# A change to a kernel

A Trainium2 kernel in raw Bass. Each change is traced through the code before it is run; then its result is given, and at the end why.

## The inputs

From the reference program:

~~~python
D_MODEL = 2048
BATCH = 1
SEQ = 256
DEPTH = 2
GRID_W = 64
HEAD_DIM = 128
A_HEADS = 8
A_KV_HEADS = 2
B_HEADS = 4
B_Q_LORA = 512
B_KV_LORA = 256
B_NOPE = 128
B_ROPE = 64
B_V = 128
C_HEADS = 4
WIN_ROWS = 8
WIN_COLS = 16
D_MIX = A_HEADS * HEAD_DIM + B_HEADS * B_V + C_HEADS * HEAD_DIM
Q_BLOCK = 128
ROPE_THETA = 10000.0
NORM_EPS = 1e-6
IN_SPLITS = (
    A_HEADS * HEAD_DIM,
    A_KV_HEADS * HEAD_DIM,
    A_KV_HEADS * HEAD_DIM,
    A_HEADS * HEAD_DIM,
    B_Q_LORA,
    B_KV_LORA,
    B_ROPE,
    B_HEADS * B_V,
    C_HEADS * HEAD_DIM,
    C_HEADS * HEAD_DIM,
    C_HEADS * HEAD_DIM,
    C_HEADS * HEAD_DIM,
)
D_IN = sum(IN_SPLITS)
DEPTH_2 = 1
MIX_WIDTH = D_MODEL
NSA_HEAD_DIM = 64
NSA_HEADS = (MIX_WIDTH // 2) // NSA_HEAD_DIM
NSA_KV_HEADS = max(1, NSA_HEADS // 4)
NSA_GROUP = NSA_HEADS // NSA_KV_HEADS
NSA_WIDTH = NSA_HEADS * NSA_HEAD_DIM
NSA_KV_WIDTH = NSA_KV_HEADS * NSA_HEAD_DIM
CMP_LEN = 32
CMP_STRIDE = 16
CMP_HIDDEN = 128
EPS = 1e-6
def setup_inputs(seed=0):
    out = dict(first_inputs(seed))
    for name, value in second_inputs(seed + 1).items():
        if name != "x":
            out[name + "_2"] = value
    return out
def setup_inputs(seed=0):
    import zlib
    import numpy as np
    out = dict(_drawn_inputs(seed))
    spreads = {}
    factors = {'b_q_norm': 2.673,
     'b_ada_2': 7.85,
     'g_norm_mix_2': 8.0,
     'g_norm_ffn_2': 26.553,
     'g_norm_final_2': 8.058,
     'cmp_pe_k_2': 8.0,
     'cmp_pe_v_2': 43.693,
     'cmp_k_w1_2': 3.299,
     'cmp_k_w2_2': 3.147,
     'g_nsa_out_2': 64.0,
     'g_ret_out_2': 8.0,
     'peer_u_2': 2.669}
    for name, (base, spread) in spreads.items():
        noise = np.random.default_rng([zlib.crc32(name.encode()), seed]).standard_normal(out[name].shape)
        drawn = base * np.exp(spread * noise) if base else spread * noise
        out[name] = __import__('jax').numpy.asarray(drawn.astype(out[name].dtype))
    for name, factor in factors.items():
        out[name] = (out[name] * factor).astype(out[name].dtype)
    return out
~~~

## The kernel

This version passes the check below. Parts that the changes do not touch are left out, as marked.

~~~python
from contextlib import ExitStack
import numpy as np
import concourse.bass as bass
from concourse import mybir
P = 128
F32 = mybir.dt.float32
F32R = mybir.dt.float32r
BF16 = mybir.dt.bfloat16
U32 = mybir.dt.uint32
ALU = mybir.AluOpType
ACT = mybir.ActivationFunctionType
AX = mybir.AxisListType.X
SEQ, DM = 256, 2048
# ... lines 14 to 16 left out
HD = 128
# ... lines 18 to 20 left out
NSA_HEADS, NSA_D = 16, 64
CMP_LEN, CMP_STRIDE = 32, 16
NCMP = (SEQ - CMP_LEN) // CMP_STRIDE + 1
RET_HEADS = 8
PEER_HEADS, KEYS, TOPK = 8, 128, 16
PAIRS = PEER_HEADS * TOPK
MODS = 6
R = 4
# ... lines 29 to 38 left out
PARTS = 4
PART = KEYS // PARTS
PART_G = PART // R
# ... lines 42 to 46 left out
BATCH = 8
assert SEQ // BATCH == PART
ADA_CG = MODS * DM // 512
ADA_H = KD // 2
ADA_TM, ADA_FM, ADA_WO = 3, 2, 2
ADA_LAYER = ADA_TM + ADA_FM + ADA_WO
ADA_TM2, ADA_FM2, ADA_WO2 = 3, 5, 2
A_TM2 = LAYERS * ADA_LAYER
A_FM2 = A_TM2 + ADA_TM2
A_WO2 = A_FM2 + ADA_FM2
assert A_WO2 + ADA_WO2 == ADA_CG
ADA_UNIT = DM // 2
ADA_UNITS = ADA_CG * ADA_H
MOD_CUTS = (0, 4 * A_TM2, 4 * A_WO2, 4 * ADA_CG)
A_Q, A_K, A_V, B_CQ, C_V, B_CKV, B_KR, TM_W = 0, 1024, 1280, 1536, 2048, 2560, 2816, 3072
QK_HEADS = 10
GATE_CHUNKS = 16
C_Q, C_K, FM_C = 16, 20, 24
V_S, V_W, V_R, TM2_W = 0, 256, 512, 1536
NQ, KC, VC, KS, KW, RQ, RK, RG, FM2_C = 0, 8, 10, 12, 14, 16, 24, 32, 40
NGATE = 3 * NSA_HEADS
SMALL = {}
_at = 0
for _name, _n in (("ident", P), ("one", 1), ("pow", 32), ("g_pre", 4 * KD), ("b_qn", 2 * 4), ("b_kvn", 2 * 2),
                  ("b_ada", MODS * KD), ("iota", P)):
    SMALL[_name] = (_at, _n)
    _at += _n
SMALL_W = _at
CONST1 = {}
_at = 0
for _name, _n in (("cos", T * 128), ("sin", T * 128), ("cos_b", T * 64), ("sin_b", T * 64),
                  ("g_qk", LAYERS * 2 * 128), ("nbr", SEQ)):
    CONST1[_name] = (_at, _n)
    _at += _n
CONST1_W = _at
CONST2 = {}
_at = 0
for _name, _n in (("dist", 3 * P), ("cmp_bias", NSA_HEADS * T * NCMP), ("w_gate", KD * NGATE), ("row_ok", T),
                  ("w2k", P), ("w2v", NSA_D), ("pe", 2 * CMP_LEN), ("g_nsa", 8), ("g_ret", 8)):
    CONST2[_name] = (_at, _n)
    _at += _n
CONST2_W = _at
DECAY_W = RET_HEADS * 3 * P
SLOPES = np.exp2(-8.0 * (np.arange(NSA_HEADS, dtype=np.float32) + 1.0) / NSA_HEADS).astype(np.float32)
def nsa_chunk(h):
    g, r = h // 4, h % 4
    return (g // 2) * 4 + r, g % 2
class Steps:
    def __init__(self, eng, sem):
        self.eng, self.sem, self.base, self.n = eng, sem, 0, 0
    def region(self, base):
        self.base, self.n = base, 0
    def __call__(self, ins):
        ins.then_inc(self.sem, 1)
        self.n += 1
# ... lines 102 to 108 stand in the diff
GATE_PARTS = 3
TOKEN_COLS = 128
def block(nc, stream, ada, cond, small, const1, const2, decays, keys, nbr_bias, g_post, g_final, x, out):
    ctx = ExitStack()
    def sb(name, shape, dt=F32):
        return ctx.enter_context(nc.sbuf_tensor(name, shape, dt))
    def sem(name):
        return ctx.enter_context(nc.semaphore(name))
    with ctx:
        X = sb("X", [P, T, DM])
        ring = sb("ring", [P, R, UNIT])
        aring = sb("aring", [P, 2, ADA_UNIT])
        SM = sb("SM", [P, SMALL_W])
        mod = sb("mod", [P, MODS * KD])
        mod_parts = sb("mod_parts", [P, ADA_UNITS])
        gsc = sb("gsc", [P, 2, KD])
        stat = sb("stat", [P, 384])
        with ExitStack() as before_experts:
            BIG = before_experts.enter_context(nc.sbuf_tensor("BIG", [P, 2 * PART * SEQ + ACTS], F32))
        pairs = []
# ... lines 129 to 141 stand in the diff
        wh, wl = sb("wh", [P, 2, UNIT], F32R), sb("wl", [P, 2, UNIT], F32R)
        act_e = [sb("act0", [P, PART, SEQ]), sb("act1", [P, PART, SEQ])]
        ps = ctx.enter_context(nc.psum_tensor("ps", [P, 8, 512], F32))
        def area(at, *dims, buf=BIG):
            n = int(np.prod(dims))
            v = buf[:, at:at + n]
            if len(dims) == 1:
                return v
            names = "abcd"[:len(dims)]
            spec = "p (" + " ".join(names) + ") -> p " + " ".join(names)
            return v.rearrange(spec, **dict(zip(names, dims)))
        def small_of(name, *dims):
            at, n = SMALL[name]
            return area(at, *(dims or (n,)), buf=SM)
        ident, one, power = small_of("ident"), small_of("one"), small_of("pow")
        g_pre = small_of("g_pre", 4, KD)
        g_cq, g_ckv = small_of("b_qn", 2, 4), small_of("b_kvn", 2, 2)
        Xn = area(ACTS, T, DM)
        hT = area(ACTS + 6144, KD, SEQ)
        Y = area(ACTS, T, DM)
        crow = area(256, 2, ADA_UNIT)
        PT = area(ACTS, T, TM_W)
        PF = area(ACTS + 6144, FM_C, SEQ)
        OT = PF[:, 0:KD, :]
        ROT, C1 = ACTS + 12288, ACTS + 14848
        rot1, rot2 = area(ROT, QK_HEADS, HD), area(ROT + 1280, QK_HEADS, HD)
        junk = [area(ROT + 1280, 512), area(ROT, 512)]
        krot = area(0, 2, T, 64)
        qkT = area(WH, QK_HEADS, SEQ)
        cqT, ckvT = area(WH + 2560, 4, SEQ), area(WH + 3584, 2, SEQ)
        qnT, qpT = area(WL, 4, SEQ), area(WL + 1024, 4, SEQ)
        knT, kpT = area(WL + 2048, 4, SEQ), area(WL + 3072, SEQ)
        prob, probT = area(HH, 4, T, SEQ), area(HH + 2048, 4, T, SEQ)
        nbias = area(HH + 4096, 4, T, SEQ)
        vB = area(HH + 6144, T, 512)
        qpe, qpe2 = area(HH + 7168, T, 4, 64), area(HH + 7680, T, 4, 64)
        gpost = area(ACTS + 6144 + KD * SEQ, DM)
        lsquares = area(ROT, T, 512)
        def c1(name, *dims):
            at, n = CONST1[name]
            return area(C1 + at, *(dims or (n,)))
        PT2 = area(ACTS, T, TM2_W)
        PF2 = area(ACTS + 3072, FM2_C, SEQ)
        C2 = ACTS + 13312
        KCZ = C2 + CONST2_W
        kcz = area(KCZ, 4, 16)
        hid = area(KCZ + 64, 2, 64)
        vcmp = area(KCZ + 192, 4, NSA_D)
        cprob = area(KCZ + 448, T * NSA_HEADS, NCMP)
        OT2 = [PF2[:, NQ:NQ + 8, :], PF2[:, RG:RG + 8, :]]
        decay3 = [area(256 + DM, 4, 3 * P), area(WL + 1536, 4, 3 * P)]
        cprobT = area(HH, T * NSA_HEADS, P)
        nprob = [area(HH, 4, 3 * P), area(HH + 1536, 4, 3 * P)]
        ntmp = area(HH + 3072, T, 4, NSA_D)
        cmp_in = [area(HH + 4096, 4, CMP_LEN, NCMP), area(HH + 6016, 4, CMP_LEN, NCMP)]
        yret = area(HH + 4096, T * RET_HEADS, HD)
# ... lines 198 to 201 left out
        def c2(name, *dims):
            at, n = CONST2[name]
            return area(C2 + at, *(dims or (n,)))
        flat = [act_e[i][:, :, :].rearrange("p a b -> p (a b)") for i in range(2)]
        table = area(2 * SEQ * 2, 2304)
        side = aring[:, :, :].rearrange("p a b -> p (a b)")
        qP = area(0, 16, SEQ, buf=flat[0])
        score = area(0, T, 16, KEYS, buf=flat[1])
        cand = area(4096, PEER_HEADS, TOPK, TOPK, buf=flat[1])
        match = area(6144, PEER_HEADS, TOPK, TOPK, buf=flat[1])
        half_v = area(0, 16, TOPK, buf=table)
        half_i = area(256, 16, TOPK, buf=table).bitcast(U32)
        half_f = area(512, 16, TOPK, buf=table)
        top_v = area(768, PEER_HEADS, TOPK, buf=table)
        pick = area(896, PEER_HEADS, TOPK, buf=table).bitcast(U32)
        pick_i = area(1024, PEER_HEADS, TOPK, buf=table).bitcast(U32)
        pick_j = area(1152, PEER_HEADS, TOPK, buf=table).bitcast(U32)
        pick_fi = area(1280, PEER_HEADS, TOPK, buf=table)
        pick_fj = area(1408, PEER_HEADS, TOPK, buf=table)
        route = area(1536, 3, T, PAIRS, buf=table)
        gsum = [area(76, PART, BATCH, buf=stat), area(0, PART, BATCH, buf=spare)]
        gate_left = area(0, SEQ, buf=spare)
        keyT = area(0, 16, KEYS, buf=side)
# ... lines 225 to 227 left out
        ysum2 = area(HH + KD * SEQ, T, DM // 2)
# ... lines 229 to 249 left out
        tm_free, fm_free = sem("tm_free"), sem("fm_free")
# ... lines 251 to 253 left out
        dve_step, pool_step = sem("dve_step"), sem("pool_step")
# ... lines 255 to 278 left out
        hi_done, lo_done = sem("hi_done"), sem("lo_done")
        hh_done, hl_done = sem("hh_done"), sem("hl_done")
        nh_done, nl_done = sem("nh_done"), sem("nl_done")
        hot_step, sum_step, hot_done, g_full, g_used = sem("hot_step"), sem("sum_step"), sem("hot_done"), sem("g_full"), sem("g_used")
# ... lines 283 to 313 left out
        def _(pe):
            mm = pe.matmul
# ... lines 316 to 321 left out
            def rows_group(g, n, pair):
                pe.wait_ge(tm_free, n + 1)
                for s in range(R):
                    split(g, s)
                    for t in range(T):
                        tok = slice(t * P, (t + 1) * P)
                        for kk in range(4):
# ... lines 329 to 331 left out
                            mm(o, hh[:, k, tok], wh[:, s % 2, w], start=first, stop=False)
                            mm(o, hh[:, k, tok], wl[:, s % 2, w], start=False, stop=False)
                            last = mm(o, hl[:, k, tok], wh[:, s % 2, w], start=False, stop=end)
                    last.then_inc(unit_done, 1)
            def up(g, c, n):
# ... lines 337 to 339 left out
                for k in range(KD):
                    w = slice(k * P, (k + 1) * P)
                    mm(o, wh[:, c % 2, w], hh[:, k, :], start=(k == 0), stop=False)
                    mm(o, wh[:, c % 2, w], hl[:, k, :], start=False, stop=False)
                    last = mm(o, wl[:, c % 2, w], hh[:, k, :], start=False, stop=(k == KD - 1))
# ... lines 345 to 358 left out
            with pe.Fori(0, LAYERS) as l:
# ... lines 360 to 370 left out
                for b in range(5):
                    for half in range(2):
                        for t in range(T):
                            at = (2 * b + half) * HD
                            last = pe.transpose(ps[:, b, half * SEQ + t * P:half * SEQ + (t + 1) * P],
                                                PT[:, t, at:at + HD], ident)
                    last.then_inc(tr_full, 1)
                for b in range(5, 8):
                    for half in range(2):
                        k = 2 * (b - 5) + half
                        at = B_CQ + k * P if k < 4 else B_CKV + (k - 4) * P
                        for t in range(T):
                            last = pe.transpose(ps[:, b, half * SEQ + t * P:half * SEQ + (t + 1) * P],
                                                PT[:, t, at:at + P], ident)
# ... lines 385 to 388 left out
                for c in range(4):
                    for k in range(4):
                        last = mm(ps[:, c // 2, (c % 2) * SEQ:(c % 2 + 1) * SEQ],
# ... lines 392 to 395 left out
                for t in range(T):
                    for k in range(4):
                        last = mm(ps[:, 4, t * 256:(t + 1) * 256], cqT[:, k, t * P:(t + 1) * P],
# ... lines 399 to 405 left out
                for c in range(4):
                    for k in range(2):
                        last = mm(ps[:, 2 + c // 2, (c % 2) * SEQ:(c % 2 + 1) * SEQ],
                                  ring[:, 2, k * 1024 + c * P:k * 1024 + (c + 1) * P], ckvT[:, k, :],
                                  start=(k == 0), stop=(k == 1))
                for t in range(T):
                    for k in range(2):
                        last = mm(ps[:, 5 + t, :], ckvT[:, k, t * P:(t + 1) * P],
# ... lines 414 to 425 left out
                def scores(i):
                    for h in range(4):
                        for t in range(T):
                            o = ps[:, h, t * SEQ:(t + 1) * SEQ]
                            q = slice(t * P, (t + 1) * P)
                            if i < 2:
                                last = mm(o, qkT[:, 4 * i + h, q], qkT[:, 8 + i, :], start=True, stop=True)
                            elif i == 2:
                                mm(o, qnT[:, h, q], knT[:, h, :], start=True, stop=False)
                                last = mm(o, qpT[0:64, h, q], kpT[0:64, :], start=False, stop=True)
                            else:
                                last = mm(o, PF[:, C_Q + h, q], PF[:, C_K + h, :], start=True, stop=True)
                    last.then_inc(s_full, 1)
                scores(0)
                for i in range(4):
# ... lines 441 to 451 left out
                    for h in range(4):
                        for kt in range(T):
# ... lines 454 to 456 left out
                            last = mm(ps[:, 4 + h // 2, (h % 2) * SEQ:(h % 2 + 1) * SEQ], v, probT[:, h, kt, :],
# ... lines 458 to 469 left out
            for t in range(T):
                for k in range(KD):
                    last = mm(ps[:, 4, t * NGATE:(t + 1) * NGATE], hT[:, k, t * P:(t + 1) * P],
# ... lines 473 to 479 left out
            for w in range(2):
                pe.wait_ge(cin_done, w + 1)
                for u in range(2):
                    unit(G_CMP, 2 * w + u)
                    for j in range(16):
                        last = mm(ps[:, 4 + 3 * w, 0:4 * NCMP], ring[:, 2 * w + u, j * P:(j + 1) * P],
# ... lines 486 to 488 left out
            mm(ps[:, 5, 0:4 * NCMP], c2("w2k"), hid[:, 0, 0:4 * NCMP], start=True, stop=True).then_inc(kc_full, 1)
            pe.wait_ge(hid_done, 2)
            for q in range(4):
                last = mm(ps[0:NCMP, 6, q * NSA_D:(q + 1) * NSA_D], hid[:, 1, q * NCMP:(q + 1) * NCMP],
# ... lines 493 to 496 left out
            for t in range(T):
                for h in range(NSA_HEADS):
                    c, half = nsa_chunk(h)
                    at = (t * NSA_HEADS + h) * NCMP
                    last = mm(ps[:, 7, at:at + NCMP], PF2[:, NQ + c, t * P:(t + 1) * P],
# ... lines 502 to 508 left out
            for j in range(T * NSA_HEADS):
                h = j % NSA_HEADS
                last = mm(ps[:, j // 8, (j % 8) * NSA_D:(j % 8 + 1) * NSA_D], cprobT[0:NCMP, j, :],
# ... lines 512 to 515 left out
            def nscores(i):
                g, br = i // 2, i % 2
                for r in range(4):
                    c, half = nsa_chunk(4 * g + r)
                    k = kz[:, br, half * 2 + g // 2, :]
                    mm(ps[:, r, 0:P], PF2[:, NQ + c, 0:P], k[:, 0:P], start=True, stop=True)
                    last = mm(ps[:, r, P:3 * P], PF2[:, NQ + c, P:SEQ], k, start=True, stop=True)
                last.then_inc(n_full, 1)
            def rscores(i):
                for r in range(4):
                    q, k = PF2[:, RQ + 4 * i + r, :], PF2[:, RK + 4 * i + r, :]
                    mm(ps[:, r, 0:SEQ], k[:, 0:P], q, start=True, stop=True)
                    last = mm(ps[:, r, SEQ:3 * P], k[:, P:SEQ], q[:, P:SEQ], start=True, stop=True)
# ... lines 529 to 532 left out
            for i in range(8):
# ... lines 534 to 541 left out
                    if i < 6:
                        nscores(i + 2)
                    else:
                        rscores(0)
                pe.wait_ge(n_pt, 2 * (i + 1))
                v = [PT2[:, kt, (V_W if br else V_S) + g * NSA_D:(V_W if br else V_S) + (g + 1) * NSA_D] for kt in range(2)]
                for r in range(4):
                    mm(ps[:, 4, r * NSA_D:(r + 1) * NSA_D], nprobT[:, r, 0:P], v[0], start=True, stop=True)
                    o = ps[:, 4, (4 + r) * NSA_D:(5 + r) * NSA_D]
                    mm(o, nprobT[:, r, P:2 * P], v[0], start=True, stop=False)
                    last = mm(o, nprobT[:, r, 2 * P:3 * P], v[1], start=False, stop=True)
                last.then_inc(n_pv, 1)
                pe.wait_ge(n_out, i + 1)
            for i in range(2):
                pe.wait_ge(r_ready, i + 1)
                if i == 0:
                    rscores(1)
                else:
                    pe.wait_ge(yret_done, 1)
                for r in range(4):
                    h = 4 * i + r
                    v = [PT2[:, st, V_R + h * HD:V_R + (h + 1) * HD] for st in range(2)]
                    o = ps[:, 4 + r // 2, (r % 2) * SEQ:(r % 2 + 1) * SEQ]
                    a = nprob[i % 2][:, r, :]
                    mm(o[:, 0:P], a[:, 0:P], v[0], start=True, stop=True)
                    mm(o[:, P:SEQ], a[:, P:SEQ], v[0], start=True, stop=False)
                    last = mm(o[:, P:SEQ], a[:, SEQ:3 * P], v[1], start=False, stop=True)
                last.then_inc(n_pv, 1)
            for kind in range(2):
                pe.wait_ge(n_normed, kind + 1)
                if kind == 0:
                    pe.wait_ge(yret_done, 2)
                for c in range(8):
                    for t in range(T):
                        src = (onsa[:, t * NSA_HEADS + 2 * c:t * NSA_HEADS + 2 * c + 2, :].rearrange("p a b -> p (a b)")
                               if kind == 0 else yret[:, t * RET_HEADS + c, :])
                        last = pe.transpose(ps[:, 4 * kind + c // 2, (c % 2) * SEQ + t * P:(c % 2) * SEQ + (t + 1) * P],
                                            src, ident)
                    if c % 2:
                        last.then_inc(ot_full, 1)
            pe.wait_ge(ot_done, 16)
            def gate_row(j, bank):
                for k in range(KD):
                    last = mm(ps[:, bank + k // 4, (k % 4) * P:(k % 4 + 1) * P],
                              mod[:, j * KD + k:j * KD + k + 1].to_broadcast([P, P]), ident, start=True, stop=True)
                return last
            pe.wait_ge(mod_done, 2)
            gate_row(2, 4).then_inc(g1_full, 1)
            operand(LAYERS + 1)
            for i in range(WO_G):
                rows_group(G_WO2 + i, N_WO2 + i, i % 2)
            prenorm(LAYERS + 1)
            def batch(n, b, bank):
# ... lines 595 to 602 stand in the diff
                b0 = (q - 1) * PART
                if q > 1:
                    pe.wait_ge(y_used, 2 * (q - 1))
                with pe.Fori(0, PART_G) as i:
                    for c in range(R):
                        if q:
                            batch(i * R + (b0 + c), c % 2, 2 * (c % 2))
                        up(i + g0, c, i * R + (n0 + c))
            def down(g, c, first, last_unit):
                split(g, c)
                for t in range(T):
                    tok = slice(t * P, (t + 1) * P)
                    passes = [(stage_h, wh), (stage_h, wl), (stage_l, wh)]
                    for j, (lhs, rhs) in enumerate(passes):
                        for d in range(4):
                            last = mm(ps[:, 4 * t + d, :], lhs[:, c % 2, tok], rhs[:, c % 2, d * 512:(d + 1) * 512],
                                      start=first and j == 0, stop=last_unit and j == 2, skip_group_check=True)
                last.then_inc(unit_done, 1)
            def down_quarter(q):
                pe.wait_ge(g_used, (q + 1) * PART)
                pe.wait_ge(fm_free, N_U + min(q + 2, PARTS) * PART + R)
                if q == PARTS - 1:
                    pe.wait_ge(y_used, 2 * PARTS)
                g0 = G_OF[f"V{q}"]
                for c in range(R):
                    down(g0, c, c == 0, False)
                with pe.Fori(g0 + 1, g0 + PART_G - 1) as g:
                    for c in range(R):
                        down(g, c, False, False)
                for c in range(R):
                    down(g0 + PART_G - 1, c, False, c == R - 1)
            def down_half_unit(g, c, p, first, last_unit):
                split(g, c)
                for i2 in range(2):
                    for t in range(T):
                        tok = slice(t * P, (t + 1) * P)
                        for j, (part, rhs) in enumerate(((0, wh), (0, wl), (1, wh))):
                            for d in range(2):
                                at = i2 * (DM // 2) + d * 512
                                last = mm(ps[:, 4 * t + 2 * p + d, :], pairs[c % 2][:, part, i2, tok], rhs[:, c % 2, at:at + 512],
                                          start=first and i2 == 0 and j == 0, stop=last_unit and i2 == 1 and j == 2,
                                          skip_group_check=True)
                last.then_inc(unit_done, 1)
            def down_halves(q):
                pe.wait_ge(g_used, (q + 1) * PART)
                pe.wait_ge(fm_free, N_U + PARTS * PART + R)
                for p in range(2):
                    g0, n0 = G_OF[HALVED] + p * PASS_G, (q + 1) * PART + p * PASS_G * R
                    if p:
                        pe.wait_ge(g_used, n0)
                        pe.wait_ge(y_used, 2 * q + 2)
                    def slots(i, first, end):
                        for c in range(R):
# ... lines 656 to 667 left out
            for t in range(T):
                for j in range(16):
                    last = mm(ps[:, 4 * t + j // 4, (j % 4) * P:(j % 4 + 1) * P], qP[:, j, t * P:(t + 1) * P],
# ... lines 671 to 689 left out
        def _(act):
# ... lines 691 to 704 left out
            def halves(src):
                return [src[:, 0:8, :], src[:, 8:16, :]]
# ... lines 707 to 720 left out
            def rows_out(dst, g, col, pair):
                act.wait_ge(unit_done, g * R + R)
                f(dst[:, :, bass.ds(col, 512)], ps[:, 2 * pair:2 * pair + 2, :], ACT.Copy).then_inc(tm_free, 1)
# ... lines 724 to 735 left out
            with act.Fori(0, LAYERS) as l:
# ... lines 737 to 782 left out
                high_operand(halves(OT))
# ... lines 784 to 796 left out
            high_operand(halves(hT))
# ... lines 798 to 848 left out
            high_operand(halves(hT))
# ... lines 850 to 853 left out
            def high_pair(g, c, chunk):
                high(g, c)
                f(pairs[c % 2][:, 0, :, :], act_e[0][:, bass.ds(chunk, 2), :], ACT.Copy).then_inc(hi_done, 1)
            def down_halves(q):
                for p in range(2):
# ... lines 859 to 862 left out
                    for c in range(R - 1):
                        high_pair(g0 + PASS_G - 1, c + 1, PART - 2 * R + 2 * (c + 1))
                    if p == 0:
                        high_pair(g0 + PASS_G, 0, 0)
                    else:
                        high(G_OF["V3"], 0)
                        act.wait_ge(g_used, PARTS * PART)
# ... lines 870 to 876 left out
            def up_quarter(q):
# ... lines 878 to 887 left out
                g, chunk = g0 + PART_G - 1, PART - R
# ... lines 889 to 897 left out
                elif q == PARTS - 1:
                    act.wait_ge(g_used, q * PART)
                    high_pair(g + 1, 0, 0)
                else:
                    high(g + 1, 0)
                    act.wait_ge(g_used, q * PART)
# ... lines 904 to 933 left out
        def _(pool):
            steps = Steps(pool, pool_step)
            pl = nc.gpsimd
            def rsqrt(parts, mean, out_ap, signal):
# ... lines 938 to 941 left out
                pl.tensor_tensor(out_ap, mean, power[:, 0:mean.shape[-1]], ALU.pow).then_inc(signal, 1)
# ... lines 943 to 953 left out
            with pool.Fori(0, LAYERS) as l:
# ... lines 955 to 967 left out
                pl.tensor_tensor(nb8, nb8, c1("nbr")[:, None, :].to_broadcast([P, 8, SEQ]), ALU.add).then_inc(bias_masked, 1)
# ... lines 969 to 1004 left out
        def _(dve):
# ... lines 1006 to 1020 left out
            def halves(src):
                return [src[:, 0:8, :], src[:, 8:16, :]]
            def low_operand(parts, use):
                for half in range(2):
                    k = slice(half * 8, half * 8 + 8)
                    dve.wait_ge(hh_done, use * 2 + (half + 1))
                    tt(hl[:, k, :], parts[half], hh[:, k, :].bitcast(F32), ALU.subtract).then_inc(hl_done, 1)
                dve.wait_ge(hl_done, use * 2 + 2)
                dve.sem_inc(dve_passed, 1)
            def low(g, c):
                dve.wait_ge(hi_done, g * R + (c + 1))
                return tt(wl[:, c % 2, :], ring[:, c, :], wh[:, c % 2, :].bitcast(F32), ALU.subtract)
            def next_low(g, c):
                low(g + (c + 1) // R, (c + 1) % R).then_inc(lo_done, 1)
            def modulation(cg, h):
# ... lines 1036 to 1038 left out
                stt(w, w, 1.0, crow[:, h % 2, :], ALU.mult, ALU.mult,
                    accum_out=mod_parts[:, bass.ds(u, 1)]).then_inc(a_used, 1)
            def take_modulation(part):
# ... lines 1042 to 1047 left out
                tt(mod[:, cols], mod[:, cols], small_of("b_ada")[:, cols], ALU.add).then_inc(mod_done, 1)
            def rotate(dst, src, tmp, cos, sin, heads, half):
                def split(a):
                    return a.rearrange("p h (a s n) -> p h a s n", a=2, s=2)
                n = cos.shape[-1]
                c3 = cos[:, None, :].to_broadcast([P, heads, n])
                s5 = sin.rearrange("p (a s n) -> p a s n", a=2, s=2)
                for s in range(2):
                    st(tt(split(tmp)[:, :, :, s, :], split(src)[:, :, :, 1 - s, :],
                          s5[:, None, :, s, :].to_broadcast([P, heads, 2, half]), ALU.mult))
# ... lines 1058 to 1069 left out
            with dve.Fori(0, LAYERS) as l:
# ... lines 1071 to 1076 left out
                for b in range(8):
                    dve.wait_ge(nh_done, l * 8 + (b + 1))
                    for k in (2 * b, 2 * b + 1):
                        ins = stt(hl[:, k, :], ps[:, b, (k % 2) * SEQ:(k % 2 + 1) * SEQ], gcol[:, k:k + 1],
                                  hh[:, k, :].bitcast(F32), ALU.mult, ALU.subtract)
# ... lines 1082 to 1099 left out
                def latents():
                    for t in range(T):
                        for at, n, j in ((B_CQ, 512, 20), (B_CKV, 256, 22)):
                            st(ts(PT[:, t, at:at + n], PT[:, t, at:at + n], rsq[:, j + t:j + t + 1], None, ALU.mult))
# ... lines 1104 to 1108 left out
                def gains(t):
                    qk = PT[:, t, 0:QK_HEADS * HD].rearrange("p (h d) -> p h d", d=HD)
                    st(tt(rot1, qk, rsq[:, 10 * t:10 * t + 10].unsqueeze(2).to_broadcast([P, QK_HEADS, HD]), ALU.mult))
                    st.done()
                    st(tt(rot1[:, 0:8], rot1[:, 0:8], g_qk[:, l, 0, :].unsqueeze(1).to_broadcast([P, 8, HD]), ALU.mult))
                    st(tt(rot1[:, 8:10], rot1[:, 8:10], g_qk[:, l, 1, :].unsqueeze(1).to_broadcast([P, 2, HD]), ALU.mult))
# ... lines 1115 to 1180 left out
                for i in range(4):
# ... lines 1182 to 1185 left out
                    tt(p8, p8, rinv[:, i % 2, :].unsqueeze(2).to_broadcast([P, 8, SEQ]), ALU.mult).then_inc(p_ready, 1)
# ... lines 1187 to 1200 left out
                low_operand(halves(OT), l)
# ... lines 1202 to 1223 left out
            low_operand(halves(hT), LAYERS)
# ... lines 1225 to 1240 left out
            for w, chunk in ((0, KC), (1, VC)):
                dve.wait_ge(zeroed, w + 2)
                for half in range(2):
                    rows = slice(half * 64, half * 64 + 64)
                    for gp in range(2):
                        for a in range(2):
                            src = PF2[rows, chunk + gp, :].rearrange("p (n b) -> p b n", b=16)[:, :, a:a + NCMP]
                            last = tt(cmp_in[w][rows, half * 2 + gp, 16 * a:16 * a + 16, :], src,
                                      pe_cols[rows, w, 16 * a:16 * a + 16].unsqueeze(2).to_broadcast([64, 16, NCMP]), ALU.add)
# ... lines 1250 to 1273 left out
            tt(cprob, cprob, cmx.unsqueeze(2).to_broadcast([P, 32, NCMP]), ALU.subtract).then_inc(cs_done, 1)
# ... lines 1275 to 1289 left out
            tt(onsa, ps[:, 0:4, :].rearrange("p b (j d) -> p (b j) d", d=NSA_D),
               cw.unsqueeze(2).to_broadcast([P, 32, NSA_D]), ALU.mult).then_inc(co_done, 1)
# ... lines 1292 to 1313 left out
            for i in range(8):
# ... lines 1315 to 1328 left out
                st(tt(ntmp.rearrange("p t r d -> p (t r) d"), ps[:, 4, :].rearrange("p (j d) -> p j d", d=NSA_D),
                      rinv[:, i % 2, :].unsqueeze(2).to_broadcast([P, 8, NSA_D]), ALU.mult))
# ... lines 1331 to 1340 left out
            tt(onsa, onsa, cw.unsqueeze(2).to_broadcast([P, 32, NSA_D]), ALU.mult).then_inc(n_normed, 1)
# ... lines 1342 to 1346 left out
            st(tt(yret, yret, crs[:, 0:16].unsqueeze(2).to_broadcast([P, 16, HD]), ALU.subtract))
# ... lines 1348 to 1354 left out
            tt(yret, yret, cw[:, 0:16].unsqueeze(2).to_broadcast([P, 16, HD]), ALU.mult).then_inc(n_normed, 1)
# ... lines 1356 to 1365 left out
                    modulation(i + A_WO2, j)
            take_modulation(2)
            dve.wait_ge(mod_done, 3)
            scales(1, 4)
            dve.wait_ge(tm_free, N_WO2 + WO_G + 2)
            dve.wait_ge(g1_full, 1)
            row = ps[:, 4:8, :].rearrange("p a b -> p (a b)")
            for t in range(T):
                st(tt(Y[:, t, :], Y[:, t, :], row, ALU.mult))
                st.done()
                tt(X[:, t, :], X[:, t, :], Y[:, t, :], ALU.add).then_inc(x_done, 1)
            dve.wait_ge(x_done, T * (LAYERS + 2))
            prenorm(LAYERS + 1, lambda k: gsc[:, 1, k:k + 1], lambda k: mod[:, 3 * KD + k:3 * KD + k + 1])
            def low_v(g, c, q):
                low(g, c)
                chunk = (g - G_OF[f"V{q}"]) * R + c
                tt(stage_l[:, c % 2, :], act_e[q % 2][:, chunk, :], stage_h[:, c % 2, :].bitcast(F32),
                   ALU.subtract).then_inc(lo_done, 1)
            dve.wait_ge(ht_done, KD * 2)
            low_operand(halves(hT), LAYERS + 2)
            with dve.Fori(G_WQ, G_WQ + WQ_G) as g:
                for c in range(R):
                    low(g + (c + 1) // R, (c + 1) % R).then_inc(lo_done, 1)
            dve.wait_ge(sc_full, 1)
            v.tensor_copy(score[:, 1].rearrange("p a b -> p (a b)"), ps[:, 4:8, :].rearrange("p a b -> p (a b)")).then_inc(sc_done, 1)
            dve.wait_ge(sc_done, 2)
            ahead_n = [0]
            def ahead():
                if ahead_n[0] < PART:
                    ahead_n[0] += 1
                    u = G_OF["U0"] * R + ahead_n[0]
                    low(u // R, u % R).then_inc(lo_done, 1)
            def top16(rows, values, indices):
                n = len(rows)
                for j in range(n):
                    st(v.max(values[j][:, 0:8], rows[j]))
                ahead()
                st.done()
                for j in range(n):
                    st(v.max_index(indices[j][:, 0:8], values[j][:, 0:8], rows[j]))
                ahead()
                st.done()
                for j in range(n):
                    st(v.match_replace(rows[j], values[j][:, 0:8], rows[j], -3.0e38))
                ahead()
                st.done()
                for j in range(n):
                    st(v.max(values[j][:, 8:16], rows[j]))
                ahead()
                st.done()
                for j in range(n):
                    st(v.max_index(indices[j][:, 8:16], values[j][:, 8:16], rows[j]))
# ... lines 1418 to 1424 stand in the diff
                st(v.tensor_copy(half_f, half_i))
                hv = half_v.rearrange("p (h s) k -> p h s k", s=2)
                st(tt(cand, hv[:, :, 0, :].unsqueeze(3).to_broadcast([P, PEER_HEADS, TOPK, TOPK]),
                      hv[:, :, 1, :].unsqueeze(2).to_broadcast([P, PEER_HEADS, TOPK, TOPK]), ALU.add))
                st.done()
                top16([cand[:, h].rearrange("p a b -> p (a b)") for h in range(PEER_HEADS)],
                      [top_v[:, h, :] for h in range(PEER_HEADS)], [pick[:, h, :] for h in range(PEER_HEADS)])
                st(ts(pick_i, pick, 4, None, ALU.logical_shift_right))
                st(ts(pick_j, pick, 15, None, ALU.bitwise_and))
                st.done()
                st(v.tensor_copy(pick_fi, pick_i))
                st(v.tensor_copy(pick_fj, pick_j))
                st.done()
                hf = half_f.rearrange("p (h s) k -> p h s k", s=2)
                for s, which in ((0, pick_fi), (1, pick_fj)):
                    shape = [P, PEER_HEADS * TOPK, TOPK]
                    m3 = match.rearrange("p h a b -> p (h a) b")
                    st(tt(m3, which.rearrange("p h k -> p (h k)").unsqueeze(2).to_broadcast(shape),
                          iota16[:, None, :].to_broadcast(shape), ALU.is_equal))
                    st.done()
                    st(tt(match, match, hf[:, :, s, :].unsqueeze(2).to_broadcast([P, PEER_HEADS, TOPK, TOPK]), ALU.mult))
                    st.done()
                    st(v.tensor_reduce(route[:, s, t, :], m3, AX, ALU.add))
                    ahead()
                    st.done()
                gates = route[:, 2, t, :].rearrange("p (h k) -> p h k", h=PEER_HEADS)
                tt(gates, top_v, top_v[:, :, 0:1].to_broadcast([P, PEER_HEADS, TOPK]), ALU.subtract).then_inc(rexp_in, 1)
            while ahead_n[0] < PART:
                ahead()
            for t in range(T):
                gates = route[:, 2, t, :].rearrange("p (h k) -> p h k", h=PEER_HEADS)
                dve.wait_ge(rexp_done, t + 1)
                st(v.tensor_reduce(hs[:, 0:8], gates, AX, ALU.add))
                st.done()
                st(v.reciprocal(hs[:, 8:16], hs[:, 0:8]))
                st.done()
# ... lines 1461 to 1486 stand in the diff
                v.tensor_reduce(gsum[b], src[:, :, :, 0:GATE_PARTS], AX, ALU.add).then_inc(sum_step, 1)
            def gated(q, n, t0, b):
                dve.wait_ge(sum_step, n + 1)
                o = act_e[q % 2][:, :, bass.ds(t0, BATCH)]
                tt(o, o, gsum[b], ALU.mult).then_inc(g_used, 1)
            def first_batch(q):
                hot_first(0, 0)
                hot_second(q, q * PART, 0, 0)
            def gate_slot(q, n, t0, c, bank=0, apart=2):
                hot_first(t0 + BATCH, (c + 1) % 2)
                hot_second(q, n + 1, t0 + BATCH, (c + 1) % 2)
                gate_sum(n, bank + apart * (c % 2), c % 2)
                gated(q, n, t0, c % 2)
            def gate_slots(q, g, i):
                for c in range(R):
                    gate_slot(q, i * R + (q * PART + c), i * R * BATCH + c * BATCH, c)
                    low(g + (c + 1) // R, (c + 1) % R).then_inc(lo_done, 1)
            def take_sum(q):
                y = ysum[q % 2]
                dve.wait_ge(g2_done, 1)
                tt(y[:, 1, :], ps[:, 4:8, :].rearrange("p a b -> p (a b)"), gate2row, ALU.mult).then_inc(y_used, 1)
            def add_sum(q):
                y = ysum[q % 2]
                dve.wait_ge(y_used, 2 * (q + 1) + 2 * (q // 3))
                st(tt(y[:, 0, :], y[:, 0, :], gate2row, ALU.mult))
                st.done()
                for t in range(T):
                    tt(X[:, t, :], X[:, t, :], y[:, t, :], ALU.add).then_inc(x_done, 1)
                dve.wait_ge(x_done, T * (LAYERS + 3 + q + q // 3))
            def low_pair(g, c, chunk):
                low(g, c)
                tt(pairs[c % 2][:, 1, :, :], act_e[0][:, bass.ds(chunk, 2), :], pairs[c % 2][:, 0, :, :].bitcast(F32),
                   ALU.subtract).then_inc(lo_done, 1)
            def take_half(p):
                dve.wait_ge(unit_done, (G_OF[HALVED] + (p + 1) * PASS_G) * R)
                tt(ysum2[:, 1, :], ps[:, 4 + 2 * p:6 + 2 * p, :].rearrange("p a b -> p (a b)"),
                   gate2row[:, p * (DM // 2):(p + 1) * (DM // 2)], ALU.mult).then_inc(y_used, 1)
            def add_half(p):
                cols = slice(p * (DM // 2), (p + 1) * (DM // 2))
                dve.wait_ge(y_used, 2 * (PARTS - 2) + 2 * (p + 1))
                st(tt(ysum2[:, 0, :], ysum2[:, 0, :], gate2row[:, cols], ALU.mult))
                st.done()
                for t in range(T):
                    tt(X[:, t, cols], X[:, t, cols], ysum2[:, t, :], ALU.add).then_inc(x_done, 1)
                dve.wait_ge(x_done, T * (LAYERS + 5 + p))
            def down_halves(q):
                for p in range(2):
                    g0, b0 = G_OF[HALVED] + p * PASS_G, p * PASS_G * R
                    n0, bank = (q + 1) * PART + b0, 2 * (1 - p)
                    if p:
                        take_half(0)
                    with dve.Fori(0, PASS_G - 1) as i:
                        for c in range(R):
                            gate_slot(q + 1, i * R + (n0 + c), i * (R * BATCH) + (b0 + c) * BATCH, c, bank, 4)
# ... lines 1541 to 1544 left out
                    for c in range(R):
                        n, t0 = n0 + i * R + c, (b0 + i * R + c) * BATCH
                        if p == 0 or c < R - 1:
                            gate_slot(q + 1, n, t0, c, bank, 4)
                        if c < R - 1:
                            low_pair(g0 + i, c + 1, PART - 2 * R + 2 * (c + 1))
                        elif p == 0:
                            low_pair(g0 + i + 1, 0, 0)
                        else:
                            gate_sum(n, bank + 4 * (c % 2), c % 2)
                            gated(q + 1, n, t0, c % 2)
                            dve.wait_ge(g_used, PARTS * PART)
                            low_v(G_OF["V3"], 0, q + 1)
            def up_quarter(q):
# ... lines 1559 to 1562 left out
                dve.wait_ge(fm_free, N_U + q * PART + R)
# ... lines 1564 to 1568 left out
                g, n, t0 = g0 + PART_G - 1, q * PART - R, SEQ - R * BATCH
                for c in range(R - 1):
                    gate_slot(q - 1, n + c, t0 + c * BATCH, c)
                    low(g, c + 1).then_inc(lo_done, 1)
                gate_sum(n + R - 1, 2 * ((R - 1) % 2), (R - 1) % 2)
                gated(q - 1, n + R - 1, t0 + (R - 1) * BATCH, (R - 1) % 2)
                dve.wait_ge(g_used, q * PART)
# ... lines 1576 to 1596 left out
            dve.wait_ge(fm_free, N_U + PARTS * PART + R)
# ... lines 1598 to 1608 left out
def rows_units(w):
    g = w.shape[1] // 512
    return w.reshape(4, 4, P, g, 512).transpose(3, 0, 2, 1, 4).reshape(4 * g, P, UNIT)
def cols_units(w):
    c = w.shape[1] // P
    return w.reshape(KD, P, c, P).transpose(2, 1, 0, 3).reshape(c, P, UNIT)
def padded(*parts):
    u = np.zeros((1, P, UNIT), np.float32)
    at = 0
    for p in parts:
        p = p.reshape(P, -1)
        u[0, :, at:at + p.shape[1]] = p
        at += p.shape[1]
    return u
def by_tile(w):
    return w.reshape(-1, P, w.shape[1]).transpose(1, 0, 2)
# ... lines 1625 to 1627 left out
def weight_stream(a):
# ... lines 1629 to 1659 left out
    u = a["peer_u_2"][0].reshape(KEYS, KEYS, KD, P).transpose(1, 3, 2, 0).reshape(KEYS, P, UNIT)
    v = a["peer_v_2"][0].reshape(KEYS, KEYS, DM).transpose(1, 0, 2)
    for name in EXPERT_ORDER:
        q = int(name[1])
        w = (u if name[0] == "U" else v)[q * PART:(q + 1) * PART]
        if name == HALVED:
            w = w.reshape(PART // 2, 2, P, 2, DM // 2).transpose(3, 0, 2, 1, 4).reshape(PART, P, UNIT)
        units.append(w)
    s = np.concatenate(units, axis=0)
    assert s.shape[0] == GROUPS * R, (s.shape, GROUPS * R)
    return s
def fill(spec, width, values):
    o = np.zeros((P, width), np.float32)
    for name, (at, n) in spec.items():
        o[:, at:at + n] = values[name]
# ... lines 1675 to 1687 left out
def host(a):
# ... lines 1689 to 1691 left out
    small = fill(SMALL, SMALL_W, {
# ... lines 1693 to 1695 left out
        "b_ada": col(b_ada), "iota": np.arange(P, dtype=np.float32)[None, :],
# ... lines 1697 to 1734 left out
    return {
        "stream": weight_stream(a), "ada": np.ascontiguousarray(ada), "cond": np.ascontiguousarray(rep(a["c_2"])), "small": small, "const1": const1,
        "const2": const2, "decays": np.ascontiguousarray(decay.astype(np.float32)),
        "keys": np.ascontiguousarray(a["peer_sub_keys_2"][0].reshape(16, KEYS, P).transpose(2, 0, 1).reshape(P, -1)),
# ... lines 1739 to 1742 left out
def kernel(**inputs):
# ... lines 1744 to 1747 left out
    args = [nc.dram_tensor(f"in_{n}", v.shape, F32, kind="ExternalInput").ap() for n, v in arrays.items()]
# ... lines 1749 to 1752 left out
~~~

## The check

Each version is built for the chip and then run in the instruction-level simulator with its race detector on. The run must end, and the outputs must be finite and agree with the reference within bounds. A version can fail by a data race, a semaphore race, a deadlock, NaN or inf, wrong values, a read of memory that it has not written, or a refusal by the build. The simulator fills memory that was never written with NaN and refuses most reads of bytes that still belong to an earlier tile.

## Change 1, to the kernel above

~~~diff
--- before.py
+++ after.py
@@ -102,7 +102,7 @@
     def done(self):
         self.eng.wait_ge(self.sem, self.base + self.n)
 DVE_STEPS, POOL_STEPS = 52, 7
-HH = 4480
+HH = 4672
 WH = HH + 2 * KD * SEQ
 WL = WH + 2 * UNIT
 ACTS = WL + 2 * UNIT
@@ -129,13 +129,13 @@
         with ExitStack() as before_stage:
             pairs.append(before_stage.enter_context(nc.sbuf_tensor("pairs0", [P, 2, 2, SEQ], F32R)))
         stage_h, stage_l = sb("stage_h", [P, 2, SEQ], F32R), sb("stage_l", [P, 2, SEQ], F32R)
-        hot1 = sb("hot1", [P, 2, KEYS, BATCH], BF16)
-        hot2 = sb("hot2", [P, 2, GATE_PARTS, PART, BATCH], BF16)
-        equal2 = sb("equal2", [P, 2, PART, BATCH], BF16)
+        hot1 = sb("hot1", [P, 2, BATCH, KEYS], BF16)
+        hot2 = sb("hot2", [P, 2, GATE_PARTS, BATCH, PART], BF16)
+        equal2 = sb("equal2", [P, 2, BATCH, PART], BF16)
         spare = sb("spare", [P, 256])
-        iota8 = sb("iota8", [P, KEYS, BATCH], BF16)
-        gate_parts = sb("gate_parts", [P, GATE_PARTS, SEQ], BF16)
-        index = sb("index", [P, 2, SEQ], BF16)
+        iota_row = sb("iota_row", [P, KEYS], BF16)
+        gate_parts = sb("gate_parts", [P, SEQ * GATE_PARTS * 2], BF16)
+        index = sb("index", [P, 2, SEQ, 2], BF16)
         with ExitStack() as before_hh:
             pairs.append(before_hh.enter_context(nc.sbuf_tensor("pairs1", [P, 2, 2, SEQ], F32R)))
         hh, hl = sb("hh", [P, KD, SEQ], F32R), sb("hl", [P, KD, SEQ], F32R)
@@ -595,8 +595,8 @@
                 pe.wait_ge(hot_done, n + 1)
                 for j in range(BATCH):
                     at = (j % 4) * TOKEN_COLS
-                    last = mm(ps[:, bank + j // 4, at:at + GATE_PARTS * PART], hot1[:, b, :, j],
-                              hot2[:, b, :, :, j].rearrange("p a b -> p (a b)"), start=True, stop=True)
+                    last = mm(ps[:, bank + j // 4, at:at + GATE_PARTS * PART], hot1[:, b, j, :],
+                              hot2[:, b, :, j, :], start=True, stop=True)
                 last.then_inc(g_full, 1)
             def up_quarter(q):
                 g0, n0 = G_OF[f"U{q}"], N_U + q * PART
@@ -1418,7 +1418,7 @@
                 ahead()
                 st.done()
             iota16 = small_of("iota")[:, 0:TOPK]
-            st(v.tensor_copy(iota8[:, :, :], small_of("iota").unsqueeze(2).to_broadcast([P, KEYS, BATCH])))
+            st(v.tensor_copy(iota_row[:, :], small_of("iota")))
             for t in range(T):
                 top16([score[:, t, j, :] for j in range(16)], [half_v[:, j, :] for j in range(16)],
                       [half_i[:, j, :] for j in range(16)])
@@ -1461,26 +1461,39 @@
                 tt(gates, gates, hs[:, 8:16].unsqueeze(2).to_broadcast([P, PEER_HEADS, TOPK]), ALU.mult).then_inc(routed, 1)
                 dve.wait_ge(routed, t + 1)
             dve.wait_ge(rt_full, 1)
-            st(v.tensor_copy(gate_parts[:, 0, :], ps[:, 2, 0:SEQ]))
-            st(v.tensor_copy(index[:, :, :], ps[:, 0:2, 0:SEQ]))
+            gate_at = gate_parts[:, :].rearrange("p (n g t two) -> p n g t two", g=GATE_PARTS, t=BATCH, two=2)
+            def twice(row):
+                return row.rearrange("p (n t) -> p n t", t=BATCH).unsqueeze(3).to_broadcast([P, SEQ // BATCH, BATCH, 2])
+            def of_batches(row):
+                return row.rearrange("p (n t) -> p n t", t=BATCH)
+            st(v.tensor_copy(gate_at[:, :, 0, :, :], twice(ps[:, 2, 0:SEQ])))
+            st(v.tensor_copy(index[:, :, :, :], ps[:, 0:2, 0:SEQ].unsqueeze(3).to_broadcast([P, 2, SEQ, 2])))
             st.done()
-            st(tt(gate_left, ps[:, 2, 0:SEQ], gate_parts[:, 0, :], ALU.subtract))
+            st(tt(of_batches(gate_left), of_batches(ps[:, 2, 0:SEQ]), gate_at[:, :, 0, :, 0], ALU.subtract))
             st.done()
-            st(v.tensor_copy(gate_parts[:, 1, :], gate_left))
+            st(v.tensor_copy(gate_at[:, :, 1, :, :], twice(gate_left)))
             st.done()
-            st(tt(gate_parts[:, 2, :], gate_left, gate_parts[:, 1, :], ALU.subtract))
+            for two in range(2):
+                st(tt(gate_at[:, :, 2, :, two], of_batches(gate_left), gate_at[:, :, 1, :, two], ALU.subtract))
             st.done()
-            def token(table, t0, n):
-                return table[:, bass.ds(t0, BATCH)].unsqueeze(1).to_broadcast([P, n, BATCH])
+            def pairs_of(table, t0, n):
+                return table[:, bass.ds(t0, BATCH), :].unsqueeze(2).to_broadcast([P, BATCH, n // 2, 2])
+            def halves(row):
+                return row.rearrange("p t (a two) -> p t a two", two=2)
+            def counts(a, n):
+                row = iota_row[:, a:a + n].rearrange("p (a two) -> p a two", two=2)
+                return row.unsqueeze(1).to_broadcast([P, BATCH, n // 2, 2])
             def hot_first(t0, b):
-                tt(hot1[:, b, :, :], token(index[:, 0, :], t0, KEYS), iota8[:, :, :], ALU.is_equal)
+                tt(halves(hot1[:, b, :, :]), pairs_of(index[:, 0, :, :], t0, KEYS), counts(0, KEYS), ALU.is_equal)
             def hot_second(q, n, t0, b):
-                tt(equal2[:, b, :, :], token(index[:, 1, :], t0, PART), iota8[:, q * PART:(q + 1) * PART, :],
+                tt(halves(equal2[:, b, :, :]), pairs_of(index[:, 1, :, :], t0, PART), counts(q * PART, PART),
                    ALU.is_equal).then_inc(hot_step, 1)
                 dve.wait_ge(hot_step, n + 1)
-                shape = [P, GATE_PARTS, PART, BATCH]
-                tt(hot2[:, b, :, :, :], equal2[:, b, :, :].unsqueeze(1).to_broadcast(shape),
-                   gate_parts[:, :, bass.ds(t0, BATCH)].unsqueeze(2).to_broadcast(shape), ALU.mult).then_inc(hot_done, 1)
+                tt(hot2[:, b, :, :, :].rearrange("p g t (a two) -> p (g t) a two", two=2),
+                   equal2[:, b, :, :].rearrange("p t s -> p (t s)").unsqueeze(1).to_broadcast([P, GATE_PARTS, BATCH * PART]),
+                   gate_parts[:, bass.ds(t0 * (2 * GATE_PARTS), BATCH * GATE_PARTS * 2)].rearrange(
+                       "p (g two) -> p g two", two=2).unsqueeze(2).to_broadcast([P, GATE_PARTS * BATCH, PART // 2, 2]),
+                   ALU.mult).then_inc(hot_done, 1)
             def gate_sum(n, bank, b):
                 dve.wait_ge(g_full, n + 1)
                 src = ps[:, bank:bank + 2, :].rearrange("p k c -> p (k c)").rearrange("p (t s i) -> p i t s", t=BATCH, s=4)
~~~

### Trace

1. The hunks, in order.
- `HH` goes from 4480 to 4672: WH, WL, ACTS, the size of BIG and every `area(HH + ...)` move.
- Allocations: `hot1`, `hot2`, `equal2` put BATCH before the key axis; `iota8` becomes `iota_row`; `gate_parts` and `index` double.
- `batch`: matmul operands become `hot1[:, b, j, :]` and `hot2[:, b, :, j, :]`; banks, `hot_done`, `g_full` unchanged.
- `iota_row` is filled by a plain copy.
- Gate split, `index` copy, `hot_first`, `hot_second` are rewritten; one more `st(...)` on `dve_step`.

2. Is the new `HH` consistent with the allocations? BIG is allocated inside `before_experts` and released, so the tensors that follow take its place; the names HH, WH, WL suggest offsets of `hh`, `wh`, `wl` inside BIG. Old sizes in fp32 words per partition: `stage_h` 512, `stage_l` 512, `hot1` 1024, `hot2` 2·3·32·8/2 = 768, `equal2` 256, `spare` 256, `iota8` 512, `gate_parts` 384, `index` 256. The sum is 4480, the old HH. `pairs0` and `pairs1` are released at once, so they add nothing and alias `stage_h/stage_l` and `hh`.
New sizes: 512, 512, 1024, 768, 256, 256, `iota_row` 64, `gate_parts` 256·3·2/2 = 768, `index` 2·256·2/2 = 512. The sum is 4672, the new HH. The aliasing holds: `hh` is again at HH, `wh` at HH + 8192.

3. Do fixed offsets below HH still fit? `table = area(1024, 2304)` spans 1024 to 3328. `decay3[0]` spans 2304 to 3840, `crow` 256 to 2304, `krot` 0 to 256; all below 4672. New positions: `hot1` 1024–2048, `hot2` 2048–2816, `equal2` 2816–3072, `spare` 3072–3328, `iota_row` 3328–3392, `gate_parts` 3392–4160, `index` 4160–4672. `iota_row` is written before the top16 loop uses `table`, and it starts exactly where `table` ends, so `route` (2560–3328) does not overwrite it. `gate_parts` and `index` lie outside `table`. `gate_left` in `spare` overlaps `route`; it is written after `dve.wait_ge(rt_full, 1)`, whose increment is in lines left out.

4. Does SBUF still hold it? BIG grows by 768 bytes. With T = 2, KD = 16 and UNIT = 2048 (from `rows_units`, four blocks of 512): X 4096, `ring` 8192, `aring` 2048, SM 128+1+32+64+8+4+96+128 = 461, `mod` 96, `mod_parts` 24·8 = 192, `gsc` 32, `stat` 384; together 15501 words. ACTS = 4672 + 8192 + 4096 + 4096 = 21056, BIG = 16384 + 21056 = 37440. Total 52941 words = 211764 bytes. The Trainium skill's page "SBUF — State Buffer" gives 224 KiB active less 16 KiB of descriptor scratch, about 208 KiB. The margin is about 1,200 bytes before alignment padding of the small tensors. Padding SM to a 128-byte multiple costs under 128 bytes; the rest are already multiples of 128. It fits.

5. Step count on `dve_step`. The loop `for two in range(2)` issues two `st` where there was one. `done()` waits for `self.base + self.n`, and `n` is counted at trace time, so this wait and later ones rise by one. `DVE_STEPS = 52` is a per-layer base; the changed code stands after the layer loop. The later `st` uses printed are in `add_sum` and `add_half`, outside any `Fori`. The `region` calls are left out.

6. Who writes `gate_parts`? `gate_at` is [P, 32, 3, 8, 2], element n·48 + g·16 + t·2 + two.
- g = 0: the copy from `twice(ps[:, 2, 0:SEQ])` writes both slots; shape [P, 32, 8, 2] on both sides. A repeated PSUM read is a source broadcast, and the output is in SBUF.
- `gate_left` = PSUM minus `gate_at[:, :, 0, :, 0]`, after `st.done()`; one PSUM input only.
- g = 1: copy of `twice(gate_left)` after `st.done()`.
- g = 2: two subtractions with disjoint outputs (two = 0, 1), after `st.done()`. The slot two = 1 starts 2 bytes into a word; the same skill page reports that operands need only start at a multiple of the element size.
All 1536 elements are written before the last `st.done()`. `index[:, :, :, :]` is written whole, [P, 2, 256, 2], three free dims; its values 0 to 127 are exact in bf16.

7. `hot_first`. Output `halves(hot1[:, b])` is [P, 8, 64, 2]. `pairs_of` gives steps (2, 0, 1) with counts (8, 64, 2): token t0 + t, the same value in both slots. `counts(0, 128)` gives steps (0, 2, 1): key 2a + two. So `hot1[p, b, t, key] = (index0[t0+t] == key)`, the old table transposed. All operands start at partition 0.

8. `hot_second`, first instruction: [P, 8, 16, 2], `counts(q*32, 32)`; for q = 3 it reads `iota_row[96:128]`, in range. The wait `hot_step >= n + 1` is kept before the read of `equal2`.
Second instruction: the output is [P, 24, 16, 2]; merging (g t) is regular, since g steps 256 = 8·32. Element order is g, t, s. The first input is [P, 3, 256] with a zero step on g: order g, t, s, 768 elements. The second starts at t0·6 with length 48: t0 = 0 gives 0–48, t0 = 128 gives 768–816 (n = 16), t0 = 248 gives 1488–1536, the exact end. Its rows are g·8 + t, broadcast over a. The product is `equal2[t, s] · part_g[t0+t]`, as before. The first input differs in shape from the output but not in count or order; the Trainium skill does not say whether the builder demands equal shapes, so no refusal follows from the printed lines.

9. Can t0 run past the end? `gate_slot` prepares t0 + 8. In `up_quarter` the tail has t0 = 224 and c = 0..2, so the last prepared is 248. In `down_halves` the last slot is skipped for p = 1, c = 3. `index[t0:t0+8]` ends at 256. Inside `Fori`, t0·6 is a register expression times a constant, a multiple of 48 elements, so alignment holds.

10. The name `halves` is redefined inside the vector function. The earlier uses, the last being `low_operand(halves(hT), LAYERS + 2)`, are traced before the redefinition, and no printed later line calls it with the old meaning.

11. `batch`. The stationary operand `hot1[:, b, j, :]` is [128, 128] bf16, unit step. The moving operand is [128, 3, 32], steps 256 and 1 inside the partition row, 96 columns in order g, s, matching the old `(a b)` order. The output `at:at + 96` with at = 0, 128, 256, 384 stays inside the bank. `gate_sum` reads column s·32 + i with `0:GATE_PARTS`, which are the written columns.

12. Ordering. `hot_done` is incremented by the `hot2` instruction, issued on the vector queue after the `hot1` write; the page "PSUM — Partial Sum Buffer" calls that queue strict FIFO. Overwriting buffer (c+1) % 2 for batch n + 1 follows `gate_sum(n - 1)`, which waited `g_full >= n`, incremented by the last matmul of batch n − 1. No wait was removed by the diff.

13. Weighing. Offsets, space, coverage and values all agree. The riskiest new access is the `gate_parts` read at `t0 * (2 * GATE_PARTS)`, closed by the `gate_at` layout and the final `st.done()`. The remaining exposure is a builder refusal of the unequal operand shapes in step 8 or of the 3-D moving operand. The version is expected to pass.

Verdict before the run: it passes the check (chance of passing: 77 in 100).

### Result

The version passed the check. It also gave the right result on a Trainium2 chip.

## Why change 1 passed

A near version failed with a data race:

~~~text
RaceCondition: Single-core race (core 0)
READ(BIG) without proper synchronization with prior op WRITE(wl) which is DVE instruction #71, but this READ is only synchronized with DVE instructions through #69.
Prior Instruction I-8774 : DVE TensorTensor wait:S[hi_done]>=R[DVE_tmp_8771] out=[dt.float32r@wl_set+2048:[[4096, 128], [1, 2048]]] in=[dt.float32@ring_set+2048:[[8192, 128], [1, 2048]], dt.float32@wh_set+2048:[[4096, 128], [1, 2048]]] op=AluOpType.subtract  update:S[lo_done]++1
[cut]
~~~

From that version to this one:

~~~diff
--- before.py
+++ after.py
@@ -103,5 +103,5 @@
         self.eng.wait_ge(self.sem, self.base + self.n)
 DVE_STEPS, POOL_STEPS = 52, 7
-HH = 4480
+HH = 4672
 WH = HH + 2 * KD * SEQ
 WL = WH + 2 * UNIT
~~~

The rule comes from the code: the tensors allocated after `before_experts` closes reuse the bytes of `BIG`, so `HH` must be at least the words allocated ahead of `hh` to keep the `ACTS` areas clear of `wl`. The new layout totals 512 + 512 + 1024 + 768 + 256 + 256 + 64 + 768 + 512 = 4672, and `HH = 4672` matches it. Then `wl` occupies words 16960 to 21056 of `BIG`, and `ACTS = WL + 2 * UNIT` is 21056, exactly its end.

The near version kept `HH = 4480` with the new tensors. There `ACTS` is 20864 while `wl` still ends at 21056, so the first 192 words of the `ACTS` areas lie inside the tail of `wl[:, 1, :]`.

The message names that write. I-8774 waits on `hi_done`, writes 2048 elements at `wl_set+2048` from `ring_set+2048` and increments `lo_done`: it is `tt(wl[:, c % 2, :], ring[:, c, :], ...)` in `low` with c = 1. The reader is given only as READ(BIG), synchronized through #69 while the write is #71. It is likely a read of a view starting at `ACTS` (`Xn`, `PT`, `Y` or `PT2`). The same lines stand in the passing kernel, protected by disjoint addresses, not by a wait. The near version on a chip: not run.

The trace in hindsight. Step 2 decided it: the old sum 4480 and the new sum 4672 both recount, and the message confirms the aliasing that the step inferred from names. The result settles the doubts of step 13: the build accepted the unequal operand shapes of step 8 and the 3-D moving operand of step 11. It also settles that the kernel fits in SBUF, as step 4 concluded; the margin is about 1,200 bytes, but the padding size was a guess that the result does not measure. Steps 3, 5 and 9 rested on left-out lines: the increment of `rt_full`, the `region` calls with the call sites of `add_sum` and `add_half`, and the value of `i` in the tail of `down_halves`.

To carry over. When a change resizes tensors that reuse a released buffer, and other code addresses that buffer by hand-written offsets, add up the new sizes and check that each offset still lands on its tensor boundary. A stale offset can make two areas overlap that no semaphore orders.
